# FFN gate and value accumulators: handshake between ScalarE and VectorE restated as a primed free-buffer semaphore

A Trainium2 kernel in raw Bass, reviewed for correctness before it was run.

## The reference

~~~python
import jax
import jax.numpy as jnp
from jax import lax
import numpy as np
D_MODEL = 1024
BATCH = 1
SEQ = 512
DEPTH = 2
GRID_W = 64
CTX_LEN = 256
HEAD_DIM = 128
A_Q_HEADS = 4
A_KV_HEADS = 2
B_Q_HEADS = 4
B_KV_HEADS = 2
A_GROUP = A_Q_HEADS // A_KV_HEADS
B_GROUP = B_Q_HEADS // B_KV_HEADS
A_QW = A_Q_HEADS * HEAD_DIM
A_KVW = A_KV_HEADS * HEAD_DIM
B_QW = B_Q_HEADS * HEAD_DIM
B_KVW = B_KV_HEADS * HEAD_DIM
ATTN_SECTIONS = (A_QW, A_KVW, A_KVW, B_QW, B_KVW, B_KVW)
ATTN_IN = A_QW + 2 * A_KVW + B_QW + 2 * B_KVW
ATTN_MIX = A_QW + B_QW
ATTN_SCALE = HEAD_DIM ** -0.5
Q_BLOCK = 128
WINDOW = 128
ROPE_THETA = 10000.0
ROPE_AXIS_DIM = HEAD_DIM // 2
GLA_HEADS = 4
GLA_KEY_DIM = D_MODEL // 2
GLA_VAL_DIM = D_MODEL
GLA_DK = GLA_KEY_DIM // GLA_HEADS
GLA_DV = GLA_VAL_DIM // GLA_HEADS
GLA_IN = 2 * GLA_KEY_DIM + 2 * GLA_VAL_DIM
GLA_GATE_RANK = 16
GLA_GATE_NORM = 16.0
GLA_CHUNK = 64
D_FF = 2816
CONV_W = 3
N_ATTN_LAYERS = (DEPTH + 1) // 2
N_GLA_LAYERS = DEPTH // 2
DEEPNORM_ALPHA = (2 * DEPTH) ** 0.25
DEEPNORM_BETA = (8 * DEPTH) ** -0.25
EPS = 1e-6
kernel_name = 'hybrid_diffusion_trunk'
def layer_norm(x, g, b):
    xf = x.astype(jnp.float32)
    mu = jnp.mean(xf, axis=-1, keepdims=True)
    var = jnp.mean(jnp.square(xf - mu), axis=-1, keepdims=True)
    return ((xf - mu) * lax.rsqrt(var + EPS) * g + b).astype(x.dtype)
def rms_norm(x, g):
    xf = x.astype(jnp.float32)
    return (xf * lax.rsqrt(jnp.mean(jnp.square(xf), axis=-1, keepdims=True) + EPS) * g).astype(x.dtype)
def to_heads(z, n_heads, head_dim):
    b, t, _ = z.shape
    return z.reshape(b, t, n_heads, head_dim).transpose(0, 2, 1, 3)
def from_heads(z):
    b, h, t, d = z.shape
    return z.transpose(0, 2, 1, 3).reshape(b, t, h * d)
def merge_groups(o):
    b, hk, g, t, d = o.shape
    return from_heads(o.reshape(b, hk * g, t, d))
def axial_rope_tables(rows):
    row = jnp.repeat(jnp.arange(rows, dtype=jnp.float32), GRID_W)
    col = jnp.tile(jnp.arange(GRID_W, dtype=jnp.float32), rows)
    inv_freq = jnp.power(ROPE_THETA, -jnp.arange(ROPE_AXIS_DIM // 2, dtype=jnp.float32) * 2.0 / ROPE_AXIS_DIM)
    ang = jnp.concatenate([row[:, None] * inv_freq, col[:, None] * inv_freq], axis=-1)
    return jnp.cos(ang), jnp.sin(ang)
def apply_rope(z, cos, sin):
    zf = z.astype(jnp.float32)
    z1, z2 = zf[..., :HEAD_DIM // 2], zf[..., HEAD_DIM // 2:]
    return jnp.concatenate([z1 * cos - z2 * sin, z1 * sin + z2 * cos], axis=-1).astype(z.dtype)
def scores(q, k):
    return jnp.einsum('bhgqd,bhkd->bhgqk', q, k).astype(jnp.float32) * ATTN_SCALE
def ada_modulation(cond, w, b):
    return jnp.split(jax.nn.silu(cond) @ w + b, 6, axis=-1)
def attn_project(h, w_in, q_norm, k_norm, rope):
    p = h @ w_in
    parts, off = [], 0
    for width in ATTN_SECTIONS:
        parts.append(p[..., off:off + width])
        off += width
    aq, ak, av, bq, bk, bv = parts
    aq = rms_norm(to_heads(aq, A_Q_HEADS, HEAD_DIM), q_norm)
    ak = rms_norm(to_heads(ak, A_KV_HEADS, HEAD_DIM), k_norm)
    av = to_heads(av, A_KV_HEADS, HEAD_DIM)
    bq = to_heads(bq, B_Q_HEADS, HEAD_DIM)
    bk = to_heads(bk, B_KV_HEADS, HEAD_DIM)
    bv = to_heads(bv, B_KV_HEADS, HEAD_DIM)
    if rope is not None:
        cos, sin = rope
        aq, ak, bq, bk = [apply_rope(z, cos, sin) for z in (aq, ak, bq, bk)]
    b, _, t, _ = aq.shape
    aq = aq.reshape(b, A_KV_HEADS, A_GROUP, t, HEAD_DIM)
    bq = bq.reshape(b, B_KV_HEADS, B_GROUP, t, HEAD_DIM)
    return aq, ak, av, bq, bk, bv
def dense_attention(q, k, v):
    p = jax.nn.softmax(scores(q, k), axis=-1)
    return jnp.einsum('bhgqk,bhkd->bhgqd', p.astype(v.dtype), v)
def global_attention_latent(q, k_lat, v_lat, k_ctx, v_ctx):
    b, hk, g, n, d = q.shape
    nb = n // Q_BLOCK
    k_all = jnp.concatenate([k_lat, k_ctx], axis=2)
    v_all = jnp.concatenate([v_lat, v_ctx], axis=2)
    q_blocks = jnp.moveaxis(q.reshape(b, hk, g, nb, Q_BLOCK, d), 3, 0)
    o = lax.map(lambda qb: dense_attention(qb, k_all, v_all), q_blocks)
    return jnp.moveaxis(o, 0, 3).reshape(b, hk, g, n, d)
def window_attention_latent(q, k_lat, v_lat, k_ctx, v_ctx, sink):
    b, hk, g, n, d = q.shape
    nb = n // Q_BLOCK
    def bands(z):
        zp = jnp.pad(z, ((0, 0), (0, 0), (Q_BLOCK, Q_BLOCK), (0, 0))).reshape(b, hk, nb + 2, Q_BLOCK, d)
        return jnp.concatenate([zp[:, :, :-2], zp[:, :, 1:-1], zp[:, :, 2:]], axis=3)
    kb, vb = bands(k_lat), bands(v_lat)
    qb = q.reshape(b, hk, g, nb, Q_BLOCK, d)
    s_band = jnp.einsum('bhgnqd,bhnkd->bhgnqk', qb, kb).astype(jnp.float32) * ATTN_SCALE
    q_pos = jnp.arange(nb)[:, None, None] * Q_BLOCK + jnp.arange(Q_BLOCK)[None, :, None]
    k_pos = jnp.arange(nb)[:, None, None] * Q_BLOCK - Q_BLOCK + jnp.arange(3 * Q_BLOCK)[None, None, :]
    valid = (jnp.abs(k_pos - q_pos) <= WINDOW) & (k_pos >= 0) & (k_pos < n)
    s_band = jnp.where(valid, s_band, -jnp.inf)
    s_ctx = jnp.einsum('bhgnqd,bhcd->bhgnqc', qb, k_ctx).astype(jnp.float32) * ATTN_SCALE
    s_sink = jnp.broadcast_to(sink.astype(jnp.float32).reshape(1, hk, g, 1, 1, 1), s_ctx.shape[:-1] + (1,))
    p = jax.nn.softmax(jnp.concatenate([s_band, s_ctx, s_sink], axis=-1), axis=-1).astype(v_lat.dtype)
    n_band = 3 * Q_BLOCK
    n_ctx = k_ctx.shape[2]
    o = (jnp.einsum('bhgnqk,bhnkd->bhgnqd', p[..., :n_band], vb)
         + jnp.einsum('bhgnqc,bhcd->bhgnqd', p[..., n_band:n_band + n_ctx], v_ctx))
    return o.reshape(b, hk, g, n, d)
def sink_attention_context(q, k, v, sink):
    b, hk, g, t, d = q.shape
    s = scores(q, k)
    s_sink = jnp.broadcast_to(sink.astype(jnp.float32).reshape(1, hk, g, 1, 1), (b, hk, g, t, 1))
    p = jax.nn.softmax(jnp.concatenate([s, s_sink], axis=-1), axis=-1)[..., :-1]
    return jnp.einsum('bhgqk,bhkd->bhgqd', p.astype(v.dtype), v)
def attn_mixer(h_lat, h_ctx, w_in, q_norm, k_norm, sink, w_out, rope, need_ctx):
    aq, ak, av, bq, bk, bv = attn_project(h_lat, w_in, q_norm, k_norm, rope)
    caq, cak, cav, cbq, cbk, cbv = attn_project(h_ctx, w_in, q_norm, k_norm, None)
    o_a = global_attention_latent(aq, ak, av, cak, cav)
    o_b = window_attention_latent(bq, bk, bv, cbk, cbv, sink)
    y_lat = jnp.concatenate([merge_groups(o_a), merge_groups(o_b)], axis=-1) @ w_out
    y_ctx = None
    if need_ctx:
        co_a = dense_attention(caq, cak, cav)
        co_b = sink_attention_context(cbq, cbk, cbv, sink)
        y_ctx = jnp.concatenate([merge_groups(co_a), merge_groups(co_b)], axis=-1) @ w_out
    return y_lat, y_ctx
def gla_project(h, w_in, w_a1, w_a2, b_a):
    b, t, _ = h.shape
    p = h @ w_in
    q = p[..., :GLA_KEY_DIM]
    k = p[..., GLA_KEY_DIM:2 * GLA_KEY_DIM]
    v = p[..., 2 * GLA_KEY_DIM:2 * GLA_KEY_DIM + GLA_VAL_DIM]
    g = p[..., 2 * GLA_KEY_DIM + GLA_VAL_DIM:]
    q = to_heads(q, GLA_HEADS, GLA_DK) * (GLA_DK ** -0.5)
    k = to_heads(k, GLA_HEADS, GLA_DK)
    v = to_heads(v, GLA_HEADS, GLA_DV)
    low = jnp.einsum('btd,zdr->zbtr', h, w_a1)
    logits = jnp.einsum('zbtr,zrk->zbtk', low, w_a2) + b_a[:, None, None, :]
    log_decay = jax.nn.log_sigmoid(logits.astype(jnp.float32)) / GLA_GATE_NORM
    log_decay = log_decay.reshape(2, b, t, GLA_HEADS, GLA_DK).transpose(0, 1, 3, 2, 4)
    return q, k, v, g, log_decay
def gla_chunk_scan(q, k, v, log_decay, s0):
    b, h, t, dk = q.shape
    dv = v.shape[-1]
    nc = t // GLA_CHUNK
    def chunks(z):
        return jnp.moveaxis(z.astype(jnp.float32).reshape(b, h, nc, GLA_CHUNK, z.shape[-1]), 2, 0)
    lower = jnp.tril(jnp.ones((GLA_CHUNK, GLA_CHUNK), dtype=bool))[:, :, None]
    def step(state, inp):
        qc, kc, vc, lc = inp
        cum = jnp.cumsum(lc, axis=2)
        rel = jnp.where(lower, cum[:, :, :, None, :] - cum[:, :, None, :, :], -jnp.inf)
        attn = jnp.einsum('bhtd,bhsd,bhtsd->bhts', qc, kc, jnp.exp(rel))
        last = cum[:, :, -1:, :]
        out = attn @ vc + jnp.einsum('bhtd,bhdv->bhtv', qc * jnp.exp(cum), state)
        state = (jnp.exp(last[:, :, 0, :, None]) * state
                 + jnp.einsum('bhsd,bhsv->bhdv', kc * jnp.exp(last - cum), vc))
        return state, out
    s_fin, out = lax.scan(step, s0.astype(jnp.float32), (chunks(q), chunks(k), chunks(v), chunks(log_decay)))
    out = jnp.moveaxis(out, 0, 2).reshape(b, h, t, dv)
    return out.astype(v.dtype), s_fin
def gla_output(o, g, head_norm, w_out):
    o = from_heads(rms_norm(o, head_norm))
    return (o * jax.nn.silu(g)) @ w_out
def gla_mixer(h_lat, h_ctx, w_in, w_a1, w_a2, b_a, head_norm, w_out, need_ctx):
    flip = lambda z: jnp.flip(z, axis=2)
    q, k, v, g, ld = gla_project(h_lat, w_in, w_a1, w_a2, b_a)
    cq, ck, cv, cg, cld = gla_project(h_ctx, w_in, w_a1, w_a2, b_a)
    s0 = jnp.zeros((q.shape[0], GLA_HEADS, GLA_DK, GLA_DV), jnp.float32)
    co_f, cs_f = gla_chunk_scan(cq, ck, cv, cld[0], s0)
    co_b, cs_b = gla_chunk_scan(flip(cq), flip(ck), flip(cv), flip(cld[1]), s0)
    o_f, _ = gla_chunk_scan(q, k, v, ld[0], cs_f)
    o_b, _ = gla_chunk_scan(flip(q), flip(k), flip(v), flip(ld[1]), cs_b)
    y_lat = gla_output(o_f + flip(o_b), g, head_norm, w_out)
    y_ctx = None
    if need_ctx:
        y_ctx = gla_output(co_f + flip(co_b), cg, head_norm, w_out)
    return y_lat, y_ctx
def conv_ffn(h, w_up, conv_w, conv_b, w_down):
    t = h.shape[1]
    u = h @ w_up
    half = CONV_W // 2
    up = jnp.pad(u, ((0, 0), (half, half), (0, 0)))
    acc = conv_b + conv_w[0] * up[:, 0:t]
    for j in range(1, CONV_W):
        acc = acc + conv_w[j] * up[:, j:j + t]
    gate, val = jnp.split(acc, 2, axis=-1)
    return (jax.nn.silu(gate) * val) @ w_down
def setup_inputs(seed: int = 0) -> dict:
    key = jax.random.key(seed)
    ks = jax.random.split(key, 23)
    def nrm(k, shape, scale):
        return jax.random.normal(k, shape, jnp.float32) * scale
    d, f = D_MODEL, D_FF
    na, ng = N_ATTN_LAYERS, N_GLA_LAYERS
    return {
        'x': nrm(ks[0], (BATCH, SEQ, d), 1.0),
        'c': nrm(ks[1], (BATCH, d), 1.0),
        'ctx': nrm(ks[2], (BATCH, CTX_LEN, d), 1.0),
        'c_ctx': nrm(ks[3], (d,), 1.0),
        'ada_w': nrm(ks[4], (DEPTH, d, 6 * d), 0.5 * d ** -0.5),
        'ada_b': nrm(ks[5], (DEPTH, 6 * d), 0.01),
        'ln_g': 1.0 + nrm(ks[6], (DEPTH, 2, d), 0.02),
        'ln_b': nrm(ks[7], (DEPTH, 2, d), 0.02),
        'ffn_w_up': nrm(ks[8], (DEPTH, d, 2 * f), d ** -0.5),
        'ffn_conv_w': nrm(ks[9], (DEPTH, CONV_W, 2 * f), CONV_W ** -0.5),
        'ffn_conv_b': nrm(ks[10], (DEPTH, 2 * f), 0.01),
        'ffn_w_down': nrm(ks[11], (DEPTH, f, d), DEEPNORM_BETA * f ** -0.5),
        'attn_w_in': nrm(ks[12], (na, d, ATTN_IN), d ** -0.5),
        'attn_q_norm': 1.0 + nrm(ks[13], (na, HEAD_DIM), 0.02),
        'attn_k_norm': 1.0 + nrm(ks[14], (na, HEAD_DIM), 0.02),
        'attn_sink': nrm(ks[15], (na, B_Q_HEADS), 0.5),
        'attn_w_out': nrm(ks[16], (na, ATTN_MIX, d), DEEPNORM_BETA * ATTN_MIX ** -0.5),
        'gla_w_in': nrm(ks[17], (ng, d, GLA_IN), d ** -0.5),
        'gla_w_a1': nrm(ks[18], (ng, 2, d, GLA_GATE_RANK), d ** -0.5),
        'gla_w_a2': nrm(ks[19], (ng, 2, GLA_GATE_RANK, GLA_KEY_DIM), GLA_GATE_RANK ** -0.5),
        'gla_b_a': 1.0 + nrm(ks[20], (ng, 2, GLA_KEY_DIM), 0.5),
        'gla_head_norm': 1.0 + nrm(ks[21], (ng, GLA_DV), 0.02),
        'gla_w_out': nrm(ks[22], (ng, GLA_VAL_DIM, d), DEEPNORM_BETA * GLA_VAL_DIM ** -0.5),
    }
def reference(x, c, ctx, c_ctx, ada_w, ada_b, ln_g, ln_b, ffn_w_up, ffn_conv_w, ffn_conv_b, ffn_w_down,
              attn_w_in, attn_q_norm, attn_k_norm, attn_sink, attn_w_out,
              gla_w_in, gla_w_a1, gla_w_a2, gla_b_a, gla_head_norm, gla_w_out):
    rows = x.shape[1] // GRID_W
    rope = axial_rope_tables(rows)
    h, hc = x, ctx
    for i in range(DEPTH):
        need_ctx = i < DEPTH - 1
        sh1, sc1, g1, sh2, sc2, g2 = [m[:, None, :] for m in ada_modulation(c, ada_w[i], ada_b[i])]
        csh1, csc1, cg1, csh2, csc2, cg2 = ada_modulation(c_ctx, ada_w[i], ada_b[i])
        a_lat = h * (1 + sc1) + sh1
        a_ctx = hc * (1 + csc1) + csh1
        j = i // 2
        if i % 2 == 0:
            y, yc = attn_mixer(a_lat, a_ctx, attn_w_in[j], attn_q_norm[j], attn_k_norm[j], attn_sink[j],
                               attn_w_out[j], rope, need_ctx)
        else:
            y, yc = gla_mixer(a_lat, a_ctx, gla_w_in[j], gla_w_a1[j], gla_w_a2[j], gla_b_a[j],
                              gla_head_norm[j], gla_w_out[j], need_ctx)
        h = layer_norm(DEEPNORM_ALPHA * h + g1 * y, ln_g[i, 0], ln_b[i, 0])
        f = conv_ffn(h * (1 + sc2) + sh2, ffn_w_up[i], ffn_conv_w[i], ffn_conv_b[i], ffn_w_down[i])
        h = layer_norm(DEEPNORM_ALPHA * h + g2 * f, ln_g[i, 1], ln_b[i, 1])
        if need_ctx:
            hc = layer_norm(DEEPNORM_ALPHA * hc + cg1 * yc, ln_g[i, 0], ln_b[i, 0])
            fc = conv_ffn(hc * (1 + csc2) + csh2, ffn_w_up[i], ffn_conv_w[i], ffn_conv_b[i], ffn_w_down[i])
            hc = layer_norm(DEEPNORM_ALPHA * hc + cg2 * fc, ln_g[i, 1], ln_b[i, 1])
    return h
_drawn_inputs = setup_inputs
def setup_inputs(seed=0):
    import zlib
    import numpy as np
    out = dict(_drawn_inputs(seed))
    spreads = {}
    factors = {'ctx': 4.134,
     'c_ctx': 3.07,
     'ada_b': 8.0,
     'ffn_conv_b': 25.443,
     'attn_q_norm': 8.0,
     'attn_k_norm': 8.0,
     'attn_sink': 64.0,
     'gla_w_a1': 3.751,
     'gla_w_a2': 3.864,
     'gla_b_a': 3.005,
     'gla_head_norm': 46.752}
    for name, (base, spread) in spreads.items():
        noise = np.random.default_rng([zlib.crc32(name.encode()), seed]).standard_normal(out[name].shape)
        drawn = base * np.exp(spread * noise) if base else spread * noise
        out[name] = jnp.asarray(drawn.astype(out[name].dtype))
    for name, factor in factors.items():
        out[name] = (out[name] * factor).astype(out[name].dtype)
    return out
~~~

## The kernel before

This version passed the check below.

Parts that the change does not touch are left out, as marked.

~~~python
from contextlib import ExitStack
import concourse.bass as bass
from concourse import mybir
FP32 = mybir.dt.float32
FP32R = mybir.dt.float32r
ALU = mybir.AluOpType
ACT = mybir.ActivationFunctionType
AX = mybir.AxisListType
P = 128
D_MODEL = 1024
KT = D_MODEL // P
LAT = 512
CTX = 256
TOK = LAT + CTX
GRID_W = 64
HEAD_DIM = 128
WINDOW = 128
N_HEADS = 4
N_KV = 2
D_FF = 2816
FT = D_FF // P
FF_GROUPS = (8, 8, 6)
CONV_W = 3
GLA_HEADS = 4
GLA_RANK = 16
GLA_CHUNK = 128
GLA_LEVELS = 7
ATTN_SCALE = HEAD_DIM ** -0.5
ALPHA = 4 ** 0.25
EPS = 1e-6
ROPE_THETA = 10000.0
MASKED = -1e30
ATTN_COLS = [0, 1, 2, 3, 4, 5, 8, 9, 10, 11, 12, 13, 6, 7, 14, 15]
HEAD_OF = {"aq": 0, "ak": 4, "bq": 6, "bk": 10, "av": 12, "bv": 14}
N_ATTN_IN = 16
S_ATTN_OUT = N_ATTN_IN
S_FFN0 = S_ATTN_OUT + KT
N_FFN = 2 * FT + KT * len(FF_GROUPS)
S_GLA = S_FFN0 + N_FFN
N_GLA_ALL = 1 + 4 + 8
N_GLA_LAT = 4 + 8
S_GLA_OUT = S_GLA + N_GLA_ALL + N_GLA_LAT
S_FFN1 = S_GLA_OUT + KT
N_SLABS = S_FFN1 + N_FFN
ADA_TILES = 48
SH1, SC1, G1, SH2, SC2, G2 = range(0, ADA_TILES, KT)
VEC_WIDTHS = [("cond", 2 * KT), ("ada_b", 2 * ADA_TILES), ("ln_g", 4 * KT), ("ln_b", 4 * KT),
              ("conv_w", 2 * CONV_W * 2 * FT), ("conv_b", 2 * 2 * FT), ("q_norm", 1), ("k_norm", 1),
              ("sink", N_HEADS), ("b_a", 2 * GLA_HEADS), ("head_norm", 2), ("eps", 1)]
VEC = {}
# ... lines 51 to 54 left out
N_VEC = _at
# ... lines 56 to 69 left out
def trunk(nc, x_in, vec_in, slabs_in, ada_in, rope_in, band_in, eye_in, a2_in, level_in, out):
    ctx = ExitStack()
    with ctx:
# ... lines 73 to 120 left out
        [norm], _ = scratch(x_at, ("norm", [6, TOK]))
        [sum1, sum2, mean, rstd, tmp, acc_g, acc_v, hid_f, pool_t], _ = scratch(
            free_at, ("sum1", [TOK]), ("sum2", [TOK]), ("mean", [TOK]), ("rstd", [TOK]), ("tmp", [2, TOK]),
            ("acc_g", [TOK]), ("acc_v", [TOK]), ("hid_f", [TOK]), ("pool_t", [2, TOK]))
        [gla_v, cum], _ = scratch(hid_at, ("gla_v", [TOK // P, 8 * P]), ("cum", [2, GLA_HEADS, TOK]))
        [a2, restart], _ = scratch(ada_at, ("a2", [2, GLA_HEADS * P]), ("restart", [TOK]))
        [gla_g], _ = scratch(ada_at, ("gla_g", [KT, LAT]))
        [gla_k, gla_q], gla_at = scratch(free_at, ("gla_k", [GLA_HEADS, TOK]), ("gla_q", [GLA_HEADS, LAT]))
        [low, soft, clipped], _ = scratch(
            gla_at, ("low", [TOK]), ("soft", [2, TOK]), ("clipped", [TOK]))
        [v_turn], _ = scratch(gla_at + 4 * TOK, ("v_turn", [2, TOK]))
        level = nc.alloc_sbuf_tensor_at("level", [P, 2 * GLA_LEVELS, P], mybir.dt.uint8, offset=gla_at)
        [q_in, o_buf, k_out], at = scratch(
            gla_at + 2 * GLA_LEVELS * P, ("q_in", [2, LAT]), ("o_buf", [2, LAT]), ("k_out", [TOK]))
        [k_tok], _ = scratch(gla_at + 2 * GLA_LEVELS * P + 8 * LAT, ("k_tok", [5, P]))
        [level_f], _ = scratch(gla_at + 2 * GLA_LEVELS * P, ("level_f", [2 * GLA_LEVELS, P]))
        [chunk_sum, decay], _ = scratch(top[0] - 448, ("chunk_sum", [2, GLA_HEADS, 6]), ("decay", [2, GLA_HEADS, 6]))
        [o_hi2, o_lo2], at = scratch(x_at, ("o_hi2", [KT, LAT]), ("o_lo2", [KT, LAT]), dtype=FP32R)
        [pairs, fade, both, o_rms], _ = scratch(
            at, ("pairs", [2, LAT]), ("fade", [3, LAT]), ("both", [2, LAT]), ("o_rms", [LAT]))
        pm = [ctx.enter_context(nc.psum_tensor(f"pm{j}", [P, 1024], FP32)) for j in range(4)]
        names = ["split_hi", "split_lo", "slab_done", "psum_free", "ada_done", "mods_done",
                 "vec_in", "x_loaded", "const_in", "cond_done", "ones_done", "x_ready", "hid_ready",
                 "act_seq", "dve_seq", "pool_seq", "out_done",
                 "ssq_done", "qkv_copied", "squared", "normed", "roped", "rope_p", "v_turned", "v_copied",
                 "score_done", "shift_done", "exp_done", "probs_done", "turned", "turn_copied", "pv_done",
                 "pv_copied", "o_hi", "gated", "residual", "summed", "stat_done", "h_ready", "mod_f",
                 "x_hi_done", "centred", "std_done", "lin_done", "silu_done", "hid_done", "hid_split",
                 "a2_in", "level_in", "level_done", "low_done", "logit_done", "abs_done", "log_done", "ld_done", "restart_done",
                 "diff_done", "fade_done", "both_done", "gram_done", "level_used", "q_diff", "q_exp", "q_done",
                 "k_diff", "k_exp", "k_done", "k_turned", "k_copied", "s_prod", "s_done", "decay_done",
                 "o_done", "o_sq", "o_ssq", "o_std", "o_rms", "o_scaled", "o_gated", "o_hi_done", "o_ready",
                 "exp_sink", "mean_out", "var_done", "std2"]
        sem = {n: ctx.enter_context(nc.semaphore(n)) for n in names}
        raw_in = [ctx.enter_context(nc.semaphore(f"raw_in{j}")) for j in range(4)]
        ada_in_sem = [ctx.enter_context(nc.semaphore(f"ada_in{j}")) for j in range(2)]
        block = ctx.enter_context(nc.Block())
        def col(name, k=0, n=1):
            return vec[:, bass.ds(VEC[name] + k, n)]
        HALVES = ((0, LAT), (LAT, TOK))
        LEVELS = 1 + 2 * GLA_LEVELS
        SCAN = ((4, 5, 0, 1, 2), (5, 4, 3, 2, 1))
        STATE = ((3, 0, 1, 2, 3), (0, 3, 2, 1, 0))
        def state(z, c):
            return h_res[:, 4 * z + c, LAT:TOK]
        def state_sum(j):
            return (pm[3][:, 256 * j:256 * (j + 1)] if j < 4 else pm[1][:, 512:768])
        def segments(b, z, h, src=None):
            m = 1 << b
            v = (cum[:, z, h, 0:LAT] if src is None else src).rearrange("p (n t) -> p n t", t=2 * m)
            mid = m - 1 if z == 0 else m
            return v[:, :, 0:m], v[:, :, m:2 * m], v[:, :, mid:mid + 1].to_broadcast([P, LAT // (2 * m), m])
        def chunks(v):
            return v.rearrange("p (n t) -> p n t", t=GLA_CHUNK)
        @block.sync
        def _(sp):
# ... lines 177 to 189 left out
            def slab_load(s, slot):
                if not (isinstance(s, int) and s < 4):
                    sp.wait_ge(sem["split_lo"], s - 3)
                sp.dma_start(raw[slot][:, :], slabs_in[s]).then_inc(raw_in[slot], 16)
# ... lines 194 to 227 left out
        def _(pe):
# ... lines 229 to 237 left out
            def slab(base, i, u, hi, lo, tokens, tiles=KT, ready=None, value=0):
                s = base + u + i * 4
                slot, out_p = (base + u) % 2, pm[(base + u) % 2]
                pe.wait_ge(sem["split_lo"], s + 1)
                if not (isinstance(s, int) and s < 2):
                    pe.wait_ge(sem["psum_free"], s - 1)
                for k in range(tiles):
                    if ready is not None:
                        pe.wait_ge(ready, value + k + 1)
                    ks = slice(k * P, (k + 1) * P)
                    for w, x in ((w_hi, hi), (w_hi, lo), (w_lo, hi)):
                        for a, b in HALVES if tokens == TOK else HALVES[:1]:
                            last = pe.matmul(out_p[:, a:b], w[slot][:, ks], x[:, k, a:b],
                                             start=(k == 0 and w is w_hi and x is hi),
                                             stop=(k == tiles - 1 and w is w_lo))
                last.then_inc(sem["slab_done"], 1)
            def stats(tokens=TOK):
# ... lines 255 to 267 left out
            for h in range(6):
                if h >= 3:
                    pe.wait_ge(sem["std_done"], h - 2)
                pe.wait_ge(sem["squared"], h + 1)
                src = square[:, h, :] if h < 5 else square_5[:, :]
# ... lines 273 to 277 left out
            for t in range(TOK // P):
                if t >= 1:
                    pe.wait_ge(sem["v_copied"], t)
                else:
                    pe.wait_ge(sem["std_done"], 6)
                for f in range(4):
                    last = pe.transpose(pm[2][:, f * P:(f + 1) * P],
# ... lines 285 to 307 left out
            def weigh(n):
                u = UNITS[n]
                pe.wait_ge(sem["turn_copied"], n + 1)
                if n == 0:
                    pe.wait_ge(sem["mods_done"], 2)
                if u["first"] and u["out"] >= 2:
                    pe.wait_ge(sem["pv_copied"], u["out"] - 1)
                at = 512 * (u["out"] % 2) + u["o0"]
# ... lines 316 to 335 left out
            ada_tiles(ADA_TILES, 24)
            def ffn(base, layer, tokens):
                s = base
                for g, tiles in enumerate(FF_GROUPS):
# ... lines 340 to 391 left out
            for h in range(GLA_HEADS):
                for z in range(2):
# ... lines 394 to 401 left out
                    if q >= 1:
                        pe.wait_ge(sem["s_done"], 5 * q)
                    if z == 0 and h >= 1:
                        pe.wait_ge(sem["o_scaled"], 2 * h)
                    for j, c in enumerate(SCAN[z]):
# ... lines 407 to 454 left out
        def _(act):
# ... lines 456 to 459 left out
            def step(base, i, u, evacuate):
                s = base + u + 4 * i
                act.wait_ge(sem["slab_done"], s + 1)
                nxt = base + u + 2
                if not (isinstance(s, int) and s + 2 >= N_SLABS):
                    act.wait_ge(raw_in[nxt % 4], 16 * (nxt // 4 + 1) + 16 * i)
                    act.activation(w_hi[nxt % 2][:, :], raw[nxt % 4][:, :], ACT.Copy).then_inc(sem["split_hi"], 1)
# ... lines 467 to 472 left out
            def modulate(n, first, tokens):
                act.wait_ge(sem["mod_f"], first + n + 1)
                act.activation(x_hi[:, n, 0:tokens], pool_t[:, n % 2, 0:tokens], ACT.Copy).then_inc(sem["x_hi_done"], 1)
            for n in range(KT):
                modulate(n, 0, TOK)
# ... lines 478 to 482 left out
            for h in range(6):
                act.wait_ge(sem["ssq_done"], h + 1)
                act.activation(norm[:, h, :], pm[h % 3][:, 0:TOK], ACT.Sqrt, bias=col("eps"), scale=1.0 / HEAD_DIM).then_inc(
                    sem["std_done"], 1)
            for t in range(TOK // P):
                act.wait_ge(sem["v_turned"], t + 1)
# ... lines 489 to 498 left out
            def exponentiate(n):
# ... lines 500 to 503 left out
                width = len(u["tiles"]) * P
                src = score[:, 0:width] if u["band"] is not None else pm[n % 2][:, 0:width]
                r = row[:, n % 8, :]
                act.activation(probs[:, n % 2, 0:width], src, ACT.Exp, bias=r[:, 1:2], scale=ATTN_SCALE,
                               accum_out=r[:, 2:3]).then_inc(sem["exp_done"], 1)
                if u["sink"] is not None:
                    act.activation(r[:, 3:4], col("sink", u["sink"]), ACT.Exp, bias=r[:, 1:2]).then_inc(
                        sem["exp_sink"], 1)
            for n in range(len(UNITS) + 1):
                if n < len(UNITS):
                    exponentiate(n)
                if n >= 1:
                    half_turn(n - 1)
                if n >= 2 and UNITS[n - 2]["last"]:
                    out_hi(UNITS[n - 2]["out"])
            out_hi(len(OUTS) - 1)
            first_res = [0]
            def residual_phase(base, layer, part, tokens):
                def evacuate(s, i, u, src):
                    n = i * 4 + u
                    done = first_res[0] + n - 1
                    if not (isinstance(done, int) and done < 1):
                        act.wait_ge(sem["residual"], done)
                    halves = HALVES if tokens == TOK else HALVES[:1]
                    for c, (a, b) in enumerate(halves):
                        last = act.activation(tmp[:, u % 2, a:b], src[:, a:b], ACT.Copy,
                                              scale=mods[:, layer, bass.ds(part + n, 1), c])
                    last.then_inc(sem["psum_free"], 1)
                if first_res[0] == 0 or base + KT == N_SLABS:
# ... lines 533 to 538 left out
                first_res[0] += KT
            def norm_phase(c, tokens):
                act.wait_ge(sem["stat_done"], c + 1)
                act.activation(mean[:, 0:tokens], pm[0][:, 0:tokens], ACT.Copy).then_inc(sem["mean_out"], 1)
                act.wait_ge(sem["var_done"], c + 1)
                act.activation(rstd[:, 0:tokens], rstd[:, 0:tokens], ACT.Sqrt, bias=col("eps")).then_inc(sem["std2"], 1)
                for n in range(KT + 1):
                    if n < KT:
                        act.wait_ge(sem["centred"], KT * c + n + 1)
                        act.activation(h_res[:, n, 0:tokens], h_res[:, n, 0:tokens], ACT.Identity,
                                       bias=col("ln_b", c * KT + n), scale=col("ln_g", c * KT + n)).then_inc(
                            sem["h_ready"], 1)
                    if n >= 1 and c < 3:
                        modulate(n - 1, KT * (c + 1), TOK if c < 2 else LAT)
            residual_phase(S_ATTN_OUT, 0, G1, TOK)
            norm_phase(0, TOK)
            def ffn(base, layer, tokens):
                s0 = base
                done = FT * layer
                for g, tiles in enumerate(FF_GROUPS):
                    with act.Fori(0, tiles // 2) as i:
                        for u in range(4):
                            def evacuate(s, i, u, src):
                                j = sum(FF_GROUPS[:g]) + 2 * i + u // 2
                                tile = j + FT * (u % 2)
                                pair = done + 2 * i + u // 2
                                acc = (acc_g, acc_v)[u % 2]
                                if not (layer == 0 and g == 0 and u < 0):
                                    act.wait_ge(sem["hid_done"], pair)
                                act.activation(acc[:, 0:tokens], src[:, 0:tokens], ACT.Identity,
                                               bias=vec[:, bass.ds(VEC["conv_b"] + 2 * FT * layer + tile, 1)],
                                               scale=vec[:, bass.ds(VEC["conv_w"] + 2 * FT * (CONV_W * layer + 1) + tile, 1)]
                                               ).then_inc(sem["lin_done"], 1)
                                if u % 2 == 1:
                                    act.wait_ge(sem["psum_free"], s)
                                    act.activation(acc_g[:, 0:tokens], acc_g[:, 0:tokens], ACT.Silu).then_inc(
                                        sem["silu_done"], 1)
                                    act.wait_ge(sem["hid_done"], pair + 1)
                                    act.activation(hid_hi[:, bass.ds(2 * i + u // 2, 1), 0:tokens],
                                                   hid_f[:, 0:tokens].rearrange("p (a b) -> p a b", a=1), ACT.Copy).then_inc(sem["hid_split"], 1)
                            step(s0, i, u, evacuate)
                    done += tiles
                    s0 += 2 * tiles
                    residual_phase(s0, layer, G2, tokens)
                    s0 += KT
            ffn(S_FFN0, 0, TOK)
            norm_phase(1, TOK)
            def take_low(s, i, u, src):
                act.activation(low[0:2 * GLA_RANK, :], src[0:2 * GLA_RANK, 0:TOK], ACT.Copy).then_inc(sem["psum_free"], 1)
                act.wait_ge(sem["psum_free"], s + 1)
                act.sem_inc(sem["low_done"], 1)
            def take_key(s, i, u, src):
                act.activation(gla_k[:, u - 1, :], src[:, 0:TOK], ACT.Copy).then_inc(sem["psum_free"], 1)
            def softplus(j):
                act.wait_ge(sem["logit_done"], j + 1)
                if j >= 2:
                    act.wait_ge(sem["ld_done"], j - 1)
                t = soft[:, j % 2, :]
                act.activation(t, pm[2 + j % 2][:, 0:TOK], ACT.Abs, bias=col("b_a", j)).then_inc(sem["abs_done"], 1)
                act.wait_ge(sem["abs_done"], j + 1)
                order.mark(act.activation(t, t, ACT.Exp, scale=-1.0))
                order.wait()
                act.activation(t, t, ACT.Ln, bias=1.0).then_inc(sem["log_done"], 1)
            step(S_GLA, 0, 0, take_low)
            for n in range(GLA_HEADS):
# ... lines 604 to 631 left out
            INV = 1.0 / 16.0
# ... lines 633 to 640 left out
            for h in range(GLA_HEADS):
                for z in range(2):
# ... lines 643 to 651 left out
                    if q >= 1:
                        act.wait_ge(sem["s_prod"], q)
                    if z == 0 and h >= 1:
                        act.wait_ge(sem["o_ready"], 2 * h)
                    act.activation(k_tok[:, :, :], pm[2][:, 0:5 * P].rearrange("p (a b) -> p a b", b=P), ACT.Copy).then_inc(
# ... lines 657 to 667 left out
                    act.activation(fade[:, m % 3, :], fade[:, m % 3, :], ACT.Exp, scale=INV).then_inc(sem["fade_done"], 1)
                act.wait_ge(sem["o_done"], h + 1)
                for vt in range(2):
                    act.activation(o_buf[:, vt, :], pm[3][:, 512 * vt:512 * (vt + 1)], ACT.Square).then_inc(sem["o_sq"], 1)
                act.wait_ge(sem["o_ssq"], h + 1)
                act.activation(o_rms[:, :], pm[1][:, 512:1024], ACT.Sqrt, bias=col("eps"), scale=1.0 / (2 * P)).then_inc(
                    sem["o_std"], 1)
                finish_head(h)
            residual_phase(S_GLA_OUT, 1, G1, LAT)
            norm_phase(2, LAT)
            ffn(S_FFN1, 1, LAT)
            norm_phase(3, LAT)
        @block.vector
        def _(dve):
            order = Order(dve, sem["dve_seq"])
            def rest(s, nxt, i=0):
                dve.wait_ge(sem["split_hi"], s + 1)
                dve.tensor_tensor(w_lo[nxt % 2][:, :], raw[nxt % 4][:, :], w_hi[nxt % 2][:, :].bitcast(FP32),
                                  ALU.subtract).then_inc(sem["split_lo"], 1)
            def step(base, i, u, evacuate=None):
                s = base + u + 4 * i
                if not (isinstance(s, int) and s + 2 >= N_SLABS):
                    rest(s + 2, base + u + 2)
                if evacuate is not None:
                    evacuate(s, i, u, pm[(base + u) % 2])
            dve.memset(mean_w[:, :], 1.0 / D_MODEL).then_inc(sem["ones_done"], 1)
            dve.memset(ones[:, :], 1.0).then_inc(sem["ones_done"], 1)
            def take_mods(layer, first, count, scales):
                got = mods[:, layer, first:first + count, :]
                at = 512 + 2 * (first + ADA_TILES * layer)
                bias = col("ada_b", ADA_TILES * layer + first, count)
                dve.wait_ge(sem["ada_done"], ADA_TILES * layer + first + count)
                for c in range(2):
                    last = dve.tensor_tensor(got[:, :, c], pm[3][:, at:at + 2 * count].rearrange("p (a b) -> p a b", b=2)[:, :, c], bias, ALU.add)
                order.mark(last)
                order.wait()
                dve.tensor_scalar(mods[:, layer, scales:scales + KT, :], mods[:, layer, scales:scales + KT, :], 1.0,
                                  None, ALU.add).then_inc(sem["mods_done"], 1)
            dve.wait_ge(sem["vec_in"], 16)
            take_mods(0, 0, 16, SC1)
            for s in range(2):
                rest(s, s)
            def x_rest(n, first, tokens):
                dve.wait_ge(sem["x_hi_done"], first + n + 1)
                dve.tensor_tensor(x_lo[:, n, 0:tokens], pool_t[:, n % 2, 0:tokens], x_hi[:, n, 0:tokens].bitcast(FP32),
                                  ALU.subtract).then_inc(sem["x_ready"], 1)
            for n in range(KT):
                x_rest(n, 0, TOK)
            with dve.Fori(0, 4) as i:
                for u in range(4):
                    step(0, i, u)
            def rotate(h, count):
                z = qkv[:, h, 0:LAT]
                b = count % 2
                if count >= 2:
                    dve.wait_ge(sem["roped"], count - 1)
                dve.tensor_tensor(rope_s[0:64, b, :], z[64:128, :], rope[64:128, 1, :], ALU.mult)
                order.mark(dve.tensor_tensor(rope_s[64:128, b, :], z[0:64, :], rope[0:64, 1, :], ALU.mult))
                dve.tensor_tensor(rope_c[:, b, :], z, rope[:, 0, :], ALU.mult).then_inc(sem["rope_p"], 1)
                order.wait()
                dve.wait_ge(sem["rope_p"], count + 1)
# ... lines 729 to 735 left out
            for h in range(6):
                dve.wait_ge(sem["std_done"], h + 1)
                order.mark(dve.reciprocal(norm[:, h, :], norm[:, h, :]))
                order.wait()
                g = col("q_norm") if h < N_HEADS else col("k_norm")
                dve.scalar_tensor_tensor(qkv[:, h, :], qkv[:, h, :], g, norm[:, h, :], ALU.mult, ALU.mult).then_inc(
                    sem["normed"], 1)
                dve.wait_ge(sem["normed"], h + 1)
# ... lines 744 to 752 left out
            def shift(n):
# ... lines 754 to 757 left out
                src = pm[n % 2]
                if u["band"] is not None:
                    at, w = u["band"]
                    if n >= 1:
# ... lines 762 to 768 left out
                if u["sink"] is None:
                    dve.tensor_scalar(r[:, 1:2], r[:, 0:1], -ATTN_SCALE, None, ALU.mult).then_inc(sem["shift_done"], 1)
                else:
                    order.mark(dve.tensor_scalar(r[:, 4:5], r[:, 0:1], ATTN_SCALE, col("sink", u["sink"]), ALU.mult, ALU.max))
                    order.wait()
                    dve.tensor_scalar(r[:, 1:2], r[:, 4:5], -1.0, None, ALU.mult).then_inc(sem["shift_done"], 1)
            def normalise(n):
                u = UNITS[n]
# ... lines 777 to 779 left out
                total = r[:, 2:3]
                if u["sink"] is not None:
                    dve.wait_ge(sem["exp_sink"], sum(x["sink"] is not None for x in UNITS[:n + 1]))
                    order.mark(dve.tensor_tensor(r[:, 5:6], r[:, 2:3], r[:, 3:4], ALU.add))
                    order.wait()
# ... lines 785 to 787 left out
                dve.tensor_scalar(probs[:, n % 2, 0:width], probs[:, n % 2, 0:width], r[:, 6:7], None,
                                  ALU.mult).then_inc(sem["probs_done"], 1)
            for n in range(len(UNITS) + 1):
                if n < len(UNITS):
                    shift(n)
                if n >= 1:
                    normalise(n - 1)
                if n >= 3 and UNITS[n - 3]["last"]:
                    out_lo(UNITS[n - 3]["out"])
            out_lo(len(OUTS) - 2) if UNITS[len(UNITS) - 2]["last"] else None
            out_lo(len(OUTS) - 1)
            def residual_phase(base, tokens, scale):
                def evacuate(s, i, u, src):
                    n = 4 * i + u
                    dve.wait_ge(sem["psum_free"], s + 1)
                    dve.scalar_tensor_tensor(h_res[:, bass.ds(n, 1), 0:tokens].rearrange("p a b -> p (a b)"),
                                             h_res[:, bass.ds(n, 1), 0:tokens].rearrange("p a b -> p (a b)"), scale,
                                             tmp[:, u % 2, 0:tokens], ALU.mult, ALU.add).then_inc(sem["residual"], 1)
                if base + KT == N_SLABS:
                    for j in range(8):
# ... lines 808 to 812 left out
            def norm_phase(c, tokens):
                dve.wait_ge(sem["mean_out"], c + 1)
                order.mark(dve.tensor_tensor(rstd[:, 0:tokens], mean[:, 0:tokens], mean[:, 0:tokens], ALU.mult))
                order.wait()
                dve.tensor_tensor(rstd[:, 0:tokens], pm[1][:, 0:tokens], rstd[:, 0:tokens], ALU.subtract).then_inc(
# ... lines 818 to 821 left out
                for n in range(KT + 1):
                    if n < KT:
                        order.mark(dve.tensor_tensor(h_res[:, n, 0:tokens], h_res[:, n, 0:tokens], mean[:, 0:tokens], ALU.subtract))
                        order.wait()
                        dve.tensor_tensor(h_res[:, n, 0:tokens], h_res[:, n, 0:tokens], rstd[:, 0:tokens], ALU.mult).then_inc(
                            sem["centred"], 1)
                    if n >= 1 and c < 3:
                        x_rest(n - 1, KT * (c + 1), TOK if c < 2 else LAT)
            residual_phase(S_ATTN_OUT, TOK, ALPHA)
            norm_phase(0, TOK)
            take_mods(1, 0, 24, SC1)
            def ffn(base, layer, tokens):
                s0 = base
                done = FT * layer
                for g, tiles in enumerate(FF_GROUPS):
                    with dve.Fori(0, tiles // 2) as i:
                        order.enter(i, 4)
                        for u in range(4):
                            def evacuate(s, i, u, src):
                                j = sum(FF_GROUPS[:g]) + 2 * i + u // 2
                                tile = j + FT * (u % 2)
                                pair = done + 2 * i + u // 2
                                acc = (acc_g, acc_v)[u % 2]
                                before = vec[:, bass.ds(VEC["conv_w"] + 2 * FT * (CONV_W * layer) + tile, 1)]
                                after = vec[:, bass.ds(VEC["conv_w"] + 2 * FT * (CONV_W * layer + 2) + tile, 1)]
                                dve.wait_ge(sem["lin_done"], 2 * pair + u % 2 + 1)
                                halves = HALVES if tokens == TOK else HALVES[:1]
                                for a, b in halves:
                                    last = dve.scalar_tensor_tensor(acc[:, a + 1:b], src[:, a:b - 1], before, acc[:, a + 1:b],
                                                                    ALU.mult, ALU.add)
                                order.mark(last)
                                order.wait()
                                for a, b in halves:
                                    last = dve.scalar_tensor_tensor(acc[:, a:b - 1], src[:, a + 1:b], after, acc[:, a:b - 1],
                                                                    ALU.mult, ALU.add)
                                last.then_inc(sem["psum_free"], 1)
                                if u % 2 == 1:
                                    dve.wait_ge(sem["psum_free"], s + 1)
                                    dve.wait_ge(sem["silu_done"], pair + 1)
                                    dve.tensor_tensor(hid_f[:, 0:tokens], acc_g[:, 0:tokens], acc_v[:, 0:tokens],
                                                      ALU.mult).then_inc(sem["hid_done"], 1)
                                    dve.wait_ge(sem["hid_split"], pair + 1)
                                    dve.tensor_tensor(hid_lo[:, bass.ds(2 * i + u // 2, 1), 0:tokens].rearrange("p a b -> p (a b)"),
                                                      hid_f[:, 0:tokens],
                                                      hid_hi[:, bass.ds(2 * i + u // 2, 1), 0:tokens].rearrange("p a b -> p (a b)").bitcast(FP32),
                                                      ALU.subtract).then_inc(sem["hid_ready"], 1)
                            step(s0, i, u, evacuate)
                        order.leave(tiles // 2)
                    done += tiles
                    s0 += 2 * tiles
                    residual_phase(s0, tokens, ALPHA if g == 0 else 1.0)
                    s0 += KT
            ffn(S_FFN0, 0, TOK)
            norm_phase(1, TOK)
            take_mods(1, 24, 24, SC2)
            order.mark(dve.memset(restart[:, :], 1.0))
            order.wait()
            order.mark(dve.memset(chunks(restart[:, :])[:, :, 0:1], 0.0))
            def decays(j):
                z, h = j // GLA_HEADS, j % GLA_HEADS
                dve.wait_ge(sem["abs_done"], j + 1)
                if j >= 1:
                    dve.wait_ge(sem["ld_done"], j)
                order.mark(dve.tensor_scalar(clipped[:, :], pm[2 + j % 2][:, 0:TOK], col("b_a", j), 0.0, ALU.add, ALU.min))
                order.wait()
                dve.wait_ge(sem["log_done"], j + 1)
                order.mark(dve.tensor_tensor(clipped[:, :], clipped[:, :], soft[:, j % 2, :], ALU.subtract))
                order.wait()
                order.mark(dve.tensor_tensor_scan(cum[:, z, h, :], restart[:, :], clipped[:, :], 0.0, ALU.mult, ALU.add))
                order.wait()
                last = dve.tensor_copy(chunk_sum[:, z, h, :].unsqueeze(2), chunks(cum[:, z, h, :])[:, :, P - 1:P])
# ... lines 893 to 925 left out
            for h in range(GLA_HEADS):
# ... lines 927 to 930 left out
                for z in range(2):
                    for j in range(5):
# ... lines 933 to 935 left out
                        dve.wait_ge(sem["s_prod"], 2 * h + z + 1)
                        if n == 10 * h and h >= 1:
                            dve.wait_ge(sem["o_done"], h)
                        src = state_sum(j)
                        if j == 0:
                            dve.tensor_copy(dst, src).then_inc(sem["s_done"], 1)
                        else:
                            dve.wait_ge(sem["s_done"], n)
                            dve.scalar_tensor_tensor(dst, state(z, STATE[z][j - 1]), decay[:, z, h, c:c + 1], src,
                                                     ALU.mult, ALU.add).then_inc(sem["s_done"], 1)
                dve.tensor_tensor(chunks(q_in[:, 1, :]), totals(1, h, 4), chunks(cum[:, 1, h, 0:LAT]), ALU.subtract).then_inc(
                    sem["q_diff"], 1)
# ... lines 948 to 962 left out
                for vt in range(2):
                    dve.scalar_tensor_tensor(o_buf[:, vt, :], pm[3][:, 512 * vt:512 * (vt + 1)], col("head_norm", vt),
                                             o_rms[:, :], ALU.mult, ALU.mult).then_inc(sem["o_scaled"], 1)
                for vt in range(2):
                    dve.wait_ge(sem["o_hi_done"], 2 * h + vt + 1)
# ... lines 968 to 974 left out
        def _(pool):
            order = Order(pool, sem["pool_seq"])
            def modulated(n, first, layer, scale, shift_, tokens):
                if first + n >= 2:
                    pool.wait_ge(sem["x_ready"], first + n - 1)
                for c, (a, b) in enumerate(HALVES if tokens == TOK else HALVES[:1]):
                    last = pool.tensor_scalar(pool_t[:, n % 2, a:b], h_res[:, n, a:b], mods[:, layer, scale + n, c:c + 1],
                                              mods[:, layer, shift_ + n, c:c + 1], ALU.mult, ALU.add)
                last.then_inc(sem["mod_f"], 1)
            pool.wait_ge(sem["x_loaded"], 16)
# ... lines 985 to 987 left out
            for h in range(6):
# ... lines 989 to 991 left out
                dst = square[:, h, :] if h < 5 else square_5[:, :]
                pool.tensor_tensor(dst, qkv[:, h, :], qkv[:, h, :], ALU.mult).then_inc(sem["squared"], 1)
            def sums_phase(first_res, c, tokens):
                order.mark(pool.memset(sum1[:, :], 0.0))
                order.mark(pool.memset(sum2[:, :], 0.0))
                order.wait()
                with pool.Fori(0, 2) as i:
                    order.enter(i, 8)
                    for u in range(4):
                        n = 4 * i + u
                        pool.wait_ge(sem["residual"], first_res + n + 1)
                        src = h_res[:, bass.ds(n, 1), 0:tokens].rearrange("p a b -> p (a b)")
                        order.mark(pool.tensor_tensor(pool_t[:, 0, 0:tokens], src, src, ALU.mult))
                        order.mark(pool.tensor_tensor(sum1[:, 0:tokens], sum1[:, 0:tokens], src, ALU.add))
                        order.wait()
# ... lines 1007 to 1022 left out
            for h in range(GLA_HEADS):
                for z in range(2):
                    pool.wait_ge(sem["k_exp"], 2 * h + z + 1)
                    pool.tensor_tensor(k_out[:, :], k_out[:, :], gla_k[:, h, :], ALU.mult).then_inc(sem["k_done"], 1)
                pool.wait_ge(sem["q_exp"], h + 1)
                for z in range(2):
                    last = pool.tensor_tensor(q_in[:, z, :], q_in[:, z, :], gla_q[:, h, :], ALU.mult)
                last.then_inc(sem["q_done"], 1)
                for lv in range(LEVELS - 1):
# ... lines 1032 to 1042 left out
                for vt in range(2):
                    pool.wait_ge(sem["o_scaled"], 2 * h + vt + 1)
                    pool.tensor_tensor(o_buf[:, vt, :], o_buf[:, vt, :], gla_g[:, 2 * h + vt, :], ALU.mult).then_inc(
                        sem["o_gated"], 1)
            pool.wait_ge(sem["o_ready"], KT)
# ... lines 1048 to 1054 left out
UNITS, OUTS = [], []
# ... lines 1056 to 1084 left out
def _slabs(attn_w_in, attn_w_out, gla_w_in, gla_w_a1, gla_w_out, ffn_w_up, ffn_w_down):
    import numpy as np
    def cut(w, n, rows=None):
# ... lines 1088 to 1090 left out
        return full.reshape(KT, P, P).transpose(1, 0, 2).reshape(P, KT * P)
    def ffn(layer):
        got, first = [], 0
        for tiles in FF_GROUPS:
# ... lines 1095 to 1119 left out
def build(nc, arrays):
    args = [nc.dram_tensor(n, a.shape, mybir.dt.from_np(a.dtype), kind="ExternalInput").ap() for n, a in arrays.items()]
    args.append(nc.dram_tensor("out", [P, KT, LAT], FP32, kind="ExternalOutput").ap())
# ... lines 1123 to 1157 left out
~~~

## The change

The semaphore that VectorE raises after each gate-times-value product is renamed `acc_free`, so that it states what ScalarE needs to know: the accumulators `acc_g` and `acc_v` may be overwritten. A small VectorE memset at the start of the kernel gives the first credit, so the first FFN pair waits for a real increment like every other pair. Both ScalarE waits are raised by one to account for that credit, and the arithmetic of the FFN stays the same.

~~~diff
--- before.py
+++ after.py
@@ -144,9 +144,9 @@
                  "act_seq", "dve_seq", "pool_seq", "out_done",
                  "ssq_done", "qkv_copied", "squared", "normed", "roped", "rope_p", "v_turned", "v_copied",
                  "score_done", "shift_done", "exp_done", "probs_done", "turned", "turn_copied", "pv_done",
                  "pv_copied", "o_hi", "gated", "residual", "summed", "stat_done", "h_ready", "mod_f",
-                 "x_hi_done", "centred", "std_done", "lin_done", "silu_done", "hid_done", "hid_split",
+                 "x_hi_done", "centred", "std_done", "lin_done", "silu_done", "acc_free", "hid_split",
                  "a2_in", "level_in", "level_done", "low_done", "logit_done", "abs_done", "log_done", "ld_done", "restart_done",
                  "diff_done", "fade_done", "both_done", "gram_done", "level_used", "q_diff", "q_exp", "q_done",
                  "k_diff", "k_exp", "k_done", "k_turned", "k_copied", "s_prod", "s_done", "decay_done",
                  "o_done", "o_sq", "o_ssq", "o_std", "o_rms", "o_scaled", "o_gated", "o_hi_done", "o_ready",
@@ -562,19 +562,18 @@
                                 j = sum(FF_GROUPS[:g]) + 2 * i + u // 2
                                 tile = j + FT * (u % 2)
                                 pair = done + 2 * i + u // 2
                                 acc = (acc_g, acc_v)[u % 2]
-                                if not (layer == 0 and g == 0 and u < 0):
-                                    act.wait_ge(sem["hid_done"], pair)
+                                act.wait_ge(sem["acc_free"], pair + 1)
                                 act.activation(acc[:, 0:tokens], src[:, 0:tokens], ACT.Identity,
                                                bias=vec[:, bass.ds(VEC["conv_b"] + 2 * FT * layer + tile, 1)],
                                                scale=vec[:, bass.ds(VEC["conv_w"] + 2 * FT * (CONV_W * layer + 1) + tile, 1)]
                                                ).then_inc(sem["lin_done"], 1)
                                 if u % 2 == 1:
                                     act.wait_ge(sem["psum_free"], s)
                                     act.activation(acc_g[:, 0:tokens], acc_g[:, 0:tokens], ACT.Silu).then_inc(
                                         sem["silu_done"], 1)
-                                    act.wait_ge(sem["hid_done"], pair + 1)
+                                    act.wait_ge(sem["acc_free"], pair + 2)
                                     act.activation(hid_hi[:, bass.ds(2 * i + u // 2, 1), 0:tokens],
                                                    hid_f[:, 0:tokens].rearrange("p (a b) -> p a b", a=1), ACT.Copy).then_inc(sem["hid_split"], 1)
                             step(s0, i, u, evacuate)
                     done += tiles
@@ -691,8 +690,9 @@
                 if evacuate is not None:
                     evacuate(s, i, u, pm[(base + u) % 2])
             dve.memset(mean_w[:, :], 1.0 / D_MODEL).then_inc(sem["ones_done"], 1)
             dve.memset(ones[:, :], 1.0).then_inc(sem["ones_done"], 1)
+            dve.memset(acc_g[:, 0:1], 0.0).then_inc(sem["acc_free"], 1)
             def take_mods(layer, first, count, scales):
                 got = mods[:, layer, first:first + count, :]
                 at = 512 + 2 * (first + ADA_TILES * layer)
                 bias = col("ada_b", ADA_TILES * layer + first, count)
@@ -858,9 +858,9 @@
                                 if u % 2 == 1:
                                     dve.wait_ge(sem["psum_free"], s + 1)
                                     dve.wait_ge(sem["silu_done"], pair + 1)
                                     dve.tensor_tensor(hid_f[:, 0:tokens], acc_g[:, 0:tokens], acc_v[:, 0:tokens],
-                                                      ALU.mult).then_inc(sem["hid_done"], 1)
+                                                      ALU.mult).then_inc(sem["acc_free"], 1)
                                     dve.wait_ge(sem["hid_split"], pair + 1)
                                     dve.tensor_tensor(hid_lo[:, bass.ds(2 * i + u // 2, 1), 0:tokens].rearrange("p a b -> p (a b)"),
                                                       hid_f[:, 0:tokens],
                                                       hid_hi[:, bass.ds(2 * i + u // 2, 1), 0:tokens].rearrange("p a b -> p (a b)").bitcast(FP32),
~~~

## The check

The check is the build for the chip, then a run in the instruction-level simulator with its race detector on. The run must end, and the outputs must be finite and agree with the reference within bounds. The ways it can end:

A. it passes
B. a data race: two accesses to the same memory (SBUF, PSUM or DRAM) that nothing orders, a PSUM bank conflict among them
C. a semaphore race: a wait that different increments can meet, or an increment or clear that is not ordered with a wait and can change what the wait sees
D. deadlock or hang: instructions wait on each other for ever, whether the build finds the cycle, the simulator stops, or the run times out
E. NaN or inf turns up in an output or on the way
F. wrong values: finite, but they differ from the reference by more than the check allows
G. a read of memory that was never written or still holds another tile's data, or an access out of bounds
H. the build refuses the kernel: no space, an operand or instruction that the hardware rules do not allow, or a check of the builder such as low-precision accumulation
I. the chip stops the program with an error

## The review, before the run

**Counts.** Before the change, product p raised `hid_done` to p+1. Now the start memset raises `acc_free` to 1 and product p raises it to p+2.

- The write of `acc_g` or `acc_v` for a pair needs products 0..pair-1 finished. That is 1 + pair credits, and the code says `act.wait_ge(sem["acc_free"], pair + 1)`.
- The copy of `hid_f` into `hid_hi` needs product `pair` itself. That is 2 + pair credits, and the code says `act.wait_ge(sem["acc_free"], pair + 2)`.

With numbers:
- Pair 0: the first wait is 1 (memset only) and the copy waits for 2 (after product 0).
- Pair 21, the last of layer 0: the waits are 22 and 23.
- Layer 1 starts from `done = FT * layer` = 22. It waits for 23, which is exactly 1 + 22 products.
- The last pair is 43: it waits for 44, then 45. The total is 1 + 44 = 45.

The groups (8, 8, 6) run 4, 4 and 3 trips with two products each, so `done += tiles` keeps step. No wait exceeds what will arrive.

**Deadlock.** For pair 0 the accumulator write needs only the memset, which waits for nothing. The product needs `silu_done` and `psum_free`, which ScalarE and VectorE raise before the `pair + 2` wait. The dependency graph is the old one with constants shifted.

**Semaphore race.** Every `acc_free` increment comes from VectorE, in its program order. The primer is followed by `order.wait()` in `take_mods`, long before the first product. No threshold can be met by a different increment from the one intended.

**`acc_g`, `acc_v`, `hid_f` reuse.** Overwriting an accumulator is still gated by the product that read it. `hid_f` is rewritten only after VectorE passed `dve.wait_ge(sem["hid_split"], pair + 1)`. Silu and the two convolution taps keep their `psum_free` and `lin_done` waits. No PSUM access changes.

**The new write.** `dve.memset(acc_g[:, 0:1], 0.0)` is the only new memory access, and it deserves the least trust. `acc_g` lies in the phase-shared area at `free_at`. Its offset is six rows of 768 fp32 (`sum1`, `sum2`, `mean`, `rstd` and two of `tmp`), which is 18,432 bytes. Attention scratch may use the same bytes.

- Engine writers there come later. VectorE's own attention work follows the `order.wait()` in `take_mods`.
- ScalarE's and GpSimd's attention work hangs on the projections. PE starts those only after `split_lo` and `x_ready`, which VectorE raises after the memset. VectorE completes in order, as marking only the `last` of several instructions already assumes.
- `pool_t`, in use early, starts at 27,648 bytes and does not overlap.
- The one unordered possibility is an initial DMA, such as rope or band, landing on that column. The allocations and the opening loads are not shown, so this cannot be closed by a line. Constants placed first in the area would end well below 18,432: rope is about 4 KiB and a three-tile band would be 1.5 KiB.

The zero itself is never used. ScalarE writes the whole of `acc_g[:, 0:tokens]` before any FFN read, and its wait on `acc_free` orders that write after the memset.

**Rename.** The names list and all three visible uses change together. A forgotten `sem["hid_done"]` in an omitted part would stop the build with a missing key. PE's FFN most likely goes by `hid_ready`, so another user is unlikely.

**Operands and numerics.** A [128, 1] fp32 memset in SBUF is an ordinary VectorE instruction. Values, dtypes and table functions are untouched, so results should match the passing version.

Chances: A 80, B 11, C 2, D 2, E 0.5, F 1, G 1, H 2, I 0.5.

Forecast: A

## The result

The version passed the check.

## Why

The FFN arithmetic is unchanged. What could break was the credit count on `acc_free`, and one new write to shared scratch.

**The credit.** `dve.memset(acc_g[:, 0:1], 0.0).then_inc(sem["acc_free"], 1)` raises the semaphore to 1, so product p raises it to p + 2.
- The old `hid_done` stood at p + 1 after the same product. Both waits rose by one, so each names the same product as before.
- The groups run 4, 4 and 3 trips of two products. With `done = FT * layer`, layer 1 starts at pair 22, and its first wait is 23 = 1 + 22.
- The last copy waits for 45 = 1 + 44, the total that arrives.
- The removed guard tested `u < 0`, which is never true, so no trip loses or gains a wait.

**The second wait carries the load.** `act.wait_ge(sem["acc_free"], pair + 2)` stands before the read of `hid_f`.
- Left at `pair + 1`, product `pair - 1` would already meet it. ScalarE could then copy `hid_f` while VectorE was still writing the current product (not run).
- From pair 1 on, the first wait is already implied. For its previous pair ScalarE waited for `(pair - 1) + 2 = pair + 1`, earlier in its own program. Only pair 0 has no previous pair whose wait implies the first wait; there it names the memset.

**No cycle.** In ScalarE's code the `pair + 1` wait stands before the activation that raises `lin_done`. In VectorE's code `dve.wait_ge(sem["lin_done"], ...)` stands before the product that raises `acc_free`.
- For pair 0 the memset gives the credit before either is reached.
- Had the waits been raised without the memset, ScalarE would wait for 1, which only product 0 could give. Product 0 would wait for `lin_done` from ScalarE (not run).

**One writer of the semaphore.** All visible increments come from VectorE in program order. A primer inside the layer code would have given a second credit in layer 1 and let its copies start one product early (not run).

**The new write.** `acc_g` sits 18,432 bytes past `free_at`, in scratch that other phases use too; `gla_q`, for one, spans 12,288 to 20,480.
- Before the FFN reads `acc_g`, ScalarE writes all of `acc[:, 0:tokens]`, behind the wait that orders it after the memset. The zero is therefore never used.
- As far as the printed lines allow it to be traced, later engine work in the area hangs on `split_lo` and `x_ready`, which VectorE raises after the memset.
- The opening DMAs and the allocations they target are in omitted lines. No printed line excludes an early load over that column. The pass with the race detector on shows no such unordered access was reported.

**The rename.** Any remaining `sem["hid_done"]` would fail the lookup at build, and the build completed.

The result does not settle whether the primer buys anything. The version before passed with a pair-0 wait of zero.

## On a chip

No chip run is shown. The memset has no wait of its own before the VectorE instructions that follow, and its ordering against any attention scratch over the same bytes rests on VectorE finishing in program order. The Trainium skill's page "VectorE: DVE Perf Modes" warns that back-to-back VectorE instructions are not a visibility fence, but here the FFN's first access to that column, ScalarE's write of `acc_g` for pair 0, waits on the memset's own increment.

## The review in hindsight

The forecast was right. The deciding step was the count of credits against waits across the group and layer boundaries, ending at "The total is 1 + 44 = 45", together with the check that pair 0 needs only the memset.

It did not weigh the two waits against each other. Setting pair p's first wait beside pair p - 1's second shows that the first is redundant after pair 0, so a value left too low would do most harm at the copy's wait, while one set too high could deadlock at either.

Its size estimate, "rope is about 4 KiB and a three-tile band would be 1.5 KiB", supposed that those constants might lie in the scratch area, which no printed line says. The review did mark that point as open and kept a chance on B for it.

The remark that the primer is followed by `order.wait()` proves less than it sounds. That wait covers a later marked instruction, so it reaches the memset only through in-order completion, which the review stated two paragraphs further on.

## What to carry to other kernels

When a semaphore already in use gets a starting credit, move every wait that must still name the same event by the same amount, and check the first trip, each loop boundary and the final total with numbers. Ask for each wait whether an earlier wait on the same engine already implies it; a value left too low does its damage at a wait that is not implied, while a value set too high can deadlock at any of them. A primer that writes memory is also a new access: find every phase that shares those bytes, opening DMAs included, and the line that orders it before them.
